# A change to a kernel

A Trainium2 kernel in raw Bass. Each change is traced through the code before it is run; then its result is given, and at the end why.

## The inputs

From the reference program:

~~~python
D_MODEL = 1024
BATCH = 1
SEQ = 256
DEPTH = 2
D_FF = 2816
FFN_HALF = 0.5
DN_HEAD_DIM = 128
DN_HEADS = D_MODEL // 128
DN_WIDTH = DN_HEADS * DN_HEAD_DIM
DN_CONV = 4
DN_CHUNK = 64
SB_HEAD_DIM = 128
SB_HEADS = D_MODEL // 128
SB_WIDTH = SB_HEADS * SB_HEAD_DIM
SB_BLOCK = 128
IN_SIZES = (3 * DN_WIDTH, DN_WIDTH, DN_HEADS, DN_HEADS, SB_WIDTH, SB_WIDTH, SB_WIDTH, D_MODEL, D_MODEL)
N_IN = 4 * DN_WIDTH + 2 * DN_HEADS + 3 * SB_WIDTH + 2 * D_MODEL
RMS_EPS = 1e-6
L2_EPS = 1e-6
CHUNK = 64
Q_BLOCK = 128
HEAD_DIM = 64
NORM_EPS = 1e-6
A_HEADS = 4
A_W = A_HEADS * HEAD_DIM
A_LEFT_CHUNKS = 8
A_MAX_REL = 128
B_HEADS = 4
B_Q_LORA = 256
B_KV_LORA = 128
B_NOPE = 64
B_ROPE = 32
B_V = 64
ROPE_THETA = 10000.0
C_HEADS = 4
C_W = C_HEADS * HEAD_DIM
FORGET_BIAS_MEAN = 3.0
CONV_CH = 256
CONV_K = 31
N_BRANCH = 4
BRANCH_W = 256
D_FF_2 = 4 * D_MODEL
IN_COLS = sum(IN_SPLITS)
_drawn_inputs = setup_inputs
def setup_inputs(seed=0):
    out = dict(first_inputs(seed))
    for name, value in second_inputs(seed + 1).items():
        if name != "x":
            out[name + "_2"] = value
    return out
def setup_inputs(seed=0):
    import zlib
    import numpy as np
    out = dict(_drawn_inputs(seed))
    spreads = {}
    factors = {'b_gate_2': 8.0,
     'rel_bias_2': 3.882,
     'g_q_lat_2': 8.0,
     'g_kv_lat_2': 7.959,
     'b_dw_2': 3.899,
     'g_conv_ln_2': 2.877,
     'b_conv_ln_2': 8.0}
    for name, (base, spread) in spreads.items():
        noise = np.random.default_rng([zlib.crc32(name.encode()), seed]).standard_normal(out[name].shape)
        drawn = base * np.exp(spread * noise) if base else spread * noise
        out[name] = __import__('jax').numpy.asarray(drawn.astype(out[name].dtype))
    for name, factor in factors.items():
        out[name] = (out[name] * factor).astype(out[name].dtype)
    return out
~~~

## The kernel

This version passes the check below. Parts that the changes do not touch are left out, as marked.

~~~python
import math
from contextlib import ExitStack
import concourse.bass as bass
from concourse import mybir
F32 = mybir.dt.float32
F32R = mybir.dt.float32r
I32 = mybir.dt.int32
ALU = mybir.AluOpType
ACT = mybir.ActivationFunctionType
AX = mybir.AxisListType
P = 128
D = 1024
T = 256
TT = T // P
KC = D // P
# ... lines 16 to 41 left out
    def __init__(self, sem, per, start=0):
        self.sem, self.per, self.start = sem, per, start
# ... lines 44 to 47 left out
def constants():
# ... lines 49 to 51 left out
    parts = {"ident": r == c, "ones": np.ones((P, P)), "le": r <= c, "ge": r >= c}
# ... lines 53 to 64 left out
def constants_2():
# ... lines 66 to 76 left out
    parts = {"ones2": np.ones((P, T)), "causal": np.where(r > c, MASKED, 0.0),
             "turn": turn, "freq": freq, "flip": r + c == P - 1,
             "even": i[:, None] % 32 == 0, "odd": i[:, None] % 32 == 1}
    at, where = 0, {}
    for name, a in parts.items():
        where[name] = (at, at + a.shape[1])
        at += a.shape[1]
    return where, np.concatenate([a.astype(np.float32) for a in parts.values()], axis=1)
CONST_AT, CONSTANTS = constants()
CONST2_AT, CONSTANTS2 = constants_2()
def hybrid_stack_kernel(nc, d, out):
    ctx = ExitStack()
    with ctx:
        def sb(name, shape, dt=F32):
            return ctx.enter_context(nc.sbuf_tensor(name, shape, dt))
        def sem(name):
            return ctx.enter_context(nc.semaphore(name))
        bank = [ctx.enter_context(nc.psum_tensor(f"bank{i}", [P, 512], F32)) for i in range(8)]
        raw = [sb(f"raw{s}", [P, UNIT]) for s in range(SLOTS)]
        whi = [sb(f"whi{s}", [P, UNIT], F32R) for s in range(SLOTS)]
        wlo = [sb(f"wlo{s}", [P, UNIT], F32R) for s in range(SLOTS)]
        x = sb("x", [P, TT, D])
        xhi = sb("xhi", [P, KC, T], F32R)
        xlo = sb("xlo", [P, KC, T], F32R)
        yhi = sb("yhi", [P, KC, T], F32R)
        ylo = sb("ylo", [P, KC, T], F32R)
        table = sb("table", [P, CONSTANTS.shape[1]])
        def const(name):
# ... lines 105 to 110 stand in the diff
        cols = sb("cols", [P, NV])
        conv_w = sb("conv_w", [P, DEPTH * 96])
        dt_bias = sb("dt_bias", [P, DEPTH * HEADS])
        a_log = sb("a_log", [P, DEPTH * HEADS])
        sumsq = sb("sumsq", [P, 4])
        lnv = sb("lnv", [P, TT])
        rstd = sb("rstd", [P, TT])
        arena = sb("arena", [P, ARENA])
        gate_bias = sb("gate_bias", [P, DEPTH * 32])
        dw = sb("dw", [P, DEPTH * 62])
        b_forget = sb("b_forget", [P, DEPTH * 4])
        rotary = sb("rotary", [96, 2 * T])
        rows = arena[:, 4096:4224]
        gate_rows = arena[0:DEPTH * 32, 4608:4736]
        dw_rows = arena[0:DEPTH * 62, 4736:4864]
        ext = arena[0:DEPTH * 4, 4864:5248]
        positions = arena[64:96, 5248:5504].bitcast(I32)
        angle, turns, angle_tmp = [arena[64:96, 5504 + i * 256:5760 + i * 256] for i in range(3)]
        bias_rows = nc.dram_tensor("bias_rows", [DEPTH * 4, 384], F32, kind="Internal")
        def bias_by_row(l):
            return bass.AP(tensor=bias_rows, offset=l * 4 * 384 + 1, ap=[[1, P], [384, 4], [1, T]])
        conv_rows = arena[0:96, 4352:4608].rearrange("p (l n) -> p l n", l=DEPTH)
        pre = [sb(f"pre{i}", [P, 2, T + 3]) for i in range(2)]
        small = sb("small", [P, 256])
        later_keys = sb("later_keys", [P, 384])
        ba_w = (sb("ba_raw", [P, KC, 16]), sb("ba_hi", [P, KC, 16], F32R), sb("ba_lo", [P, KC, 16], F32R))
# ... lines 137 to 139 left out
        hhi = [yhi[:, 2 * i:2 * i + 2, :] for i in range(2)]
        hlo = [ylo[:, 2 * i:2 * i + 2, :] for i in range(2)]
# ... lines 142 to 207 left out
        def split_hi(e, n):
# ... lines 209 to 211 left out
            e.activation(whi[s][:], raw[s][:], ACT.Copy).then_inc(hi_done[s], 1)
        def split_hi_half(e, n, i):
# ... lines 214 to 217 left out
            up = e.activation(whi[s][:, part], raw[s][:, part], ACT.Copy)
            if i:
                up.then_inc(hi_done[s], 1)
        def split_lo(e, n):
# ... lines 222 to 224 left out
            e.tensor_tensor(wlo[s][:], raw[s][:], whi[s][:].bitcast(F32), ALU.subtract).then_inc(lo_done[s], 1)
# ... lines 226 to 296 left out
        def rstd_act(e, j, between=None):
            e.wait_ge(x_early, 2 * j + 1)
            e.activation(xn[:, 0, :], x[:, 0, :], ACT.Square, accum_out=sumsq[:, 0:1]).then_inc(sumsq_done, 1)
# ... lines 300 to 304 left out
            e.activation(xn[:, 1, 0:512], x[:, 1, 0:512], ACT.Square, accum_out=sumsq[:, 1:2]).then_inc(sumsq_done, 1)
# ... lines 306 to 310 left out
            e.activation(xn[:, 1, 512:], x[:, 1, 512:], ACT.Square, accum_out=sumsq[:, 3:4]).then_inc(sumsq_done, 1)
# ... lines 312 to 319 left out
        def xhi_act(e, j, gain):
            for c in range(KC):
                e.wait_ge(xt_done, j * KC + (c + 1))
                e.activation(xhi[:, c, :], tp[c], ACT.Copy, scale=gain(c)).then_inc(xhi_done, 1)
# ... lines 324 to 331 left out
        def xlo_dve(e, j, gain):
            for c in range(KC):
                e.wait_ge(xhi_done, j * KC + (c + 1))
                e.scalar_tensor_tensor(xlo[:, c, :], tp[c], gain(c), xhi[:, c, :].bitcast(F32),
                                       ALU.mult, ALU.subtract).then_inc(xlo_done, 1)
# ... lines 337 to 427 left out
        def ffn1_act(e, l, r0, u0, j, f, gain):
# ... lines 429 to 452 left out
            def split_h(i):
# ... lines 454 to 457 left out
                e.activation(hhi[i % 2].rearrange("p c t -> p (c t)"), hbuf, ACT.Copy).then_inc(hhi_done, 1)
# ... lines 459 to 494 left out
        def ffn1_dve(e, l, r0, u0, j, f, gain):
# ... lines 496 to 508 left out
            def log_sigmoid_of_gate(i):
                n = f * FF1_BLOCKS + i
                e.wait_ge(ln_gate, n + 1)
                e.scalar_tensor_tensor(eg, gate_of(i)[:], 0.0, eg, ALU.min, ALU.subtract).then_inc(log_sigmoid, 1)
# ... lines 513 to 521 left out
            def split_h(i):
                e.wait_ge(hhi_done, f * FF1_BLOCKS + i + 1)
                e.tensor_tensor(hlo[i % 2].rearrange("p c t -> p (c t)"), hbuf,
                                hhi[i % 2].rearrange("p c t -> p (c t)").bitcast(F32), ALU.subtract).then_inc(hlo_done, 1)
            split_lo(e, unit(r0, u0 + 2))
            for i in range(FF1_BLOCKS):
                if i:
                    split_lo(e, unit(r0, u0 + 3 * i + 1))
                log_sigmoid_of_gate(i)
                split_lo(e, unit(r0, u0 + (3 * i + 2 if i else 3)))
                gate_h(i)
                if 0 < i < FF1_BLOCKS - 1:
                    split_lo(e, unit(r0, u0 + 3 * i + 3))
                split_h(i)
                if first and i == 0:
                    setup_dve(e)
            if first:
                tables_dve(e)
            split_lo(e, unit(r0, u0 + U_FFN1))
            border_dve(e, unit(r0, u0 + 32), 0.5, j)
        KINDS = ("q", "k", "v", "sq", "sk", "sv", "z")
        KIND_COL = (0, D, 2 * D, 4 * D + 16, 5 * D + 16, 6 * D + 16, 3 * D)
        GATE_A_COL, GATE_B_COL = 7 * D + 16, 8 * D + 16
        BA_COL = 4 * D
        IN1 = (("sk", 0), ("sq", 0), ("q", 0), ("sv", 0), ("sk", 1), ("q", 1), ("sq", 1), ("sv", 1), ("q", 2), ("sk", 2),
               ("sq", 2), ("q", 3), ("sv", 2), ("sk", 3), ("k", 0), ("sq", 3), ("sv", 3), ("k", 1), ("k", 2), ("z", 0),
               ("k", 3), ("z", 1), ("v", 0), ("z", 2), ("v", 1), ("z", 3), ("v", 2), ("v", 3))
        N1 = len(IN1)
        CONV = [n for n in range(N1) if IN1[n][0] in ("q", "k", "v")]
# ... lines 551 to 556 stand in the diff
        feat = [arena[:, k * 2048:(k + 1) * 2048].rearrange("p (h t) -> p h t", t=T) for k in (0, 1, 2, 4, 5)]
        qT, kT, vT, sqT, skT = feat
        zT = arena[:, 6144:8192].rearrange("p (h t) -> p h t", t=T)
        sv = arena[:, 12288:14336].rearrange("p (t n) -> p t n", t=TT)
# ... lines 561 to 566 stand in the diff
            a = 8192 + (j * GROUPS + g) * 512
            return arena[:, a:a + 512].rearrange("p (i n) -> p i n", i=4)
        Ab, Mb, Lb, Ub, Tb = [[dbuf(g, j) for g in range(GROUPS)] for j in range(5)]
        egb = [arena[:, 18464 + g * 256:18464 + (g + 1) * 256].rearrange("p (i n) -> p i n", i=2) for g in range(GROUPS)]
        T_blocks = arena[:, 16384:18432].rearrange("p (b c) -> p b c", c=BLK)
        M_blocks = arena[:, 10240:12288].rearrange("p (b c) -> p b c", c=BLK)
        small_l, small_t, small_o = [arena[:, a:a + n] for a, n in ((10240, 256), (10496, 256), (10752, 64))]
        quarter = [p[:, :, 3:3 + T] for p in pre]
        merged = arena[:, 8192:10240].rearrange("p (c t) -> p c t", t=T)
        sgms = [arena[:, a:a + 512].rearrange("p (h t) -> p h t", h=2) for a in (10240, 11264)]
        ba_turn = sg[0][0:16, 0:T]
        ytmp = arena[:, 10752:11264].rearrange("p (h t) -> p h t", h=2)
        ba, bt, bu, beta, gg, cum, ebg = [small[:, i * 32:(i + 1) * 32] for i in range(7)]
        ekd = small[:, 224:232]
        glast = small[:, 232:240]
        ba_raw, ba_hi, ba_lo = ba_w
        def ev(name, per):
            return Event(sem(name), per)
        ba_in = ev("ba_in", 1)
        V = {n: ev(n, p) for n, p in dict(
# ... lines 587 to 593 stand in the diff
            attn_done=4, m_ready=4, gathered=1, l_compact=1, t_first=1, t_outer=14, t_step=14, spread=4, scattered=4, t_kept_v=2,
            t_kept_s=2, m_product=12, w_kept=12, tu_product=16, tu_done=16,
            kv_turned=4, k_scaled=4, v_scaled=4, uw_product=4, u_kept=4, w_copied=4, s_product=4, s_kept=4,
            ws_product=4, v_new=4, q_decayed=4, od_product=4, od_squared=4, od_sum=4, od_ln=4, od_r=4, od_norm=4,
            od_gated=4, oa_hi=4, oa_lo=4,
            p_abs=8, p_exp=8, p_ln=8, p_min=8, p_sigmoid=8, p_scaled=8, p_merged=8, m_hi=4, m_lo=4).items()}
        V["ba_lo_done"].start = 1
        def mix1_unit(r0, u0, n):
            return unit(r0, u0 + n)
        def mix1_sync(e, l, r0, u0):
            w = d["w_in"]
            def columns(w, c):
                return w[l, :, c:c + 256].rearrange("(c p) n -> p c n", p=P)
            e.wait_ge(V["ba_lo_done"].sem, 1 + l)
            e.dma_start(ba_raw[:], w[l, :, BA_COL:BA_COL + 16].rearrange("(c p) n -> p c n", p=P)).then_inc(ba_in.sem, 16)
            for n in range(N1):
                kind, g = IN1[n]
                load_unit(e, unit(r0, u0 + n), columns(w, KIND_COL[KINDS.index(kind)] + g * 256), as_in, True)
            for k, (gc, wb) in enumerate(((GATE_B_COL, d["w_branch_b"]), (GATE_A_COL, d["w_branch_a"]))):
                for g in range(4):
                    n = N1 + 8 * k + 2 * g
                    load_unit(e, unit(r0, u0 + n), columns(w, gc + g * 256), as_in)
                    load_unit(e, unit(r0, u0 + n + 1), columns(wb, g * 256), as_in)
            for g in range(4):
                load_unit(e, unit(r0, u0 + 44 + g),
                          d["w_out"][l, g * 256:(g + 1) * 256, :].rearrange("(c p) n -> p c n", p=P), as_out)
# ... lines 620 to 631 left out
        def head_at(n, after):
            return HEAD_AT.index(n - after) if n - after in HEAD_AT else None
        def mix1_pe(e, l, r0, u0, j):
            norm_pe(e, j)
            e.wait_ge(*V["ba_hi_done"](l))
            e.wait_ge(*V["ba_lo_done"](l))
            for c in range(KC):
                chunk_ready(e, j, c)
                mm = product3(e, bank[4][0:16, 0:T], ba_hi[:, c, :], ba_lo[:, c, :], xhi[:, c, :], xlo[:, c, :],
                              c == 0, c == KC - 1)
            mm.then_inc(V["ba_product"].sem, 1)
            for n in range(N1 + TAIL):
                if n < N1:
                    if n >= 2:
                        kept_unit(e, l, n - 2)
                    if IN1[n][0] == "sv":
                        row_unit(e, unit(r0, u0 + n), bank[n % 2], xhi, xlo)
                    else:
                        feature_product(e, unit(r0, u0 + n), bank[n % 2], xhi, xlo)
                if n == 1:
                    e.wait_ge(*V["ba_copied"](l))
                    e.sem_inc(tensor_waited)
                    for t in range(TT):
                        mm = e.transpose(bank[4][:, t * 16:(t + 1) * 16], ba_turn[:, t * P:(t + 1) * P], ident[0:16, 0:16])
                    mm.then_inc(V["ba_turned"].sem, 1)
                if n == 4:
                    e.wait_ge(*V["g_done"](l))
# ... lines 659 to 668 stand in the diff
                    stick_out_pe(e, l, head_at(n, 2))
                if head_at(n, 0) is not None:
                    stick_scores_pe(e, l, head_at(n, 0))
            mix1_delta_pe(e, l, r0, u0)
            for n in range(2, PAIRS):
                pair_gate_pe(e, l, r0, u0, n)
                pair_branch_pe(e, l, r0, u0, n)
            e.wait_ge(*V["od_gated"](l, GROUPS - 1))
            part = [(xhi[:, 2 * g:2 * g + 2, :], xlo[:, 2 * g:2 * g + 2, :]) for g in range(4)]
            for g in range(2):
                e.wait_ge(*V["m_lo"](l, g))
                row_product(e, unit(r0, u0 + 44 + g), *part[g], g == 0)
            e.wait_ge(*V["m_lo"](l, 2))
            last_rows(e, unit(r0, u0 + 46), part[2], unit(r0, u0 + 47), part[3], lambda: e.wait_ge(*V["m_lo"](l, 3)))
        def pair_gate_pe(e, l, r0, u0, n):
            if n == 1:
                e.wait_ge(*V["l_done"](l, place(2)))
            elif 2 <= n < 4:
                e.wait_ge(*V["od_r"](l, 2 * n - 4))
            elif n >= 4:
                e.wait_ge(*V["p_scaled"](l, n - 2))
            feature_product(e, unit(r0, u0 + N1 + 2 * n), gate_bank(n), xhi, xlo)
        def pair_branch_pe(e, l, r0, u0, n):
            if n < 2:
                e.wait_ge(*V["l_done"](l, place(2 * n + 1)))
            elif n < 4:
# ... lines 695 to 697 left out
            feature_product(e, unit(r0, u0 + N1 + 2 * n + 1), branch_out_bank(n), yhi, ylo)
# ... lines 699 to 702 left out
        def kept_unit(e, l, n):
            if n in CONV:
                e.wait_ge(*V["pre_copied"](l, CONV.index(n)))
            else:
                e.wait_ge(*V["kept"](l, PLAIN.index(n)))
        def norm_input(e, l, n):
            if n in SILU:
                e.wait_ge(*V["silu"](l, SILU.index(n)))
            else:
                e.wait_ge(*V["kept"](l, PLAIN.index(n)))
# ... lines 713 to 715 left out
        def home(n):
            kind, g = IN1[n]
            return HOME[KINDS.index(kind)][:, 2 * g:2 * g + 2, :].rearrange("p h t -> p (h t)")
        def silu_log_act(e, l, n):
            m = SILU.index(n)
            if n in CONV:
                e.wait_ge(*V["tap"](l, CONV.index(n) * 4 + 3))
            else:
                e.wait_ge(*V["kept"](l, PLAIN.index(n)))
            if m >= 2:
                e.wait_ge(*V["silu"](l, m - 2))
            e.activation(sg[m % 2], home(n), ACT.Abs).then_inc(V["s_abs"].sem, 1)
# ... lines 728 to 731 left out
        def silu_exp_act(e, l, n):
            m = SILU.index(n)
            e.wait_ge(*V["s_min"](l, m))
            e.activation(sg[m % 2], sg[m % 2], ACT.Exp).then_inc(V["s_sigmoid"].sem, 1)
        def silu_min_dve(e, l, n):
            m = SILU.index(n)
            e.wait_ge(*V["s_ln"](l, m))
            e.scalar_tensor_tensor(sg[m % 2], home(n), 0.0, sg[m % 2], ALU.min, ALU.subtract).then_inc(V["s_min"].sem, 1)
        def silu_pool(e, l, n):
            m = SILU.index(n)
            e.wait_ge(*V["s_sigmoid"](l, m))
            e.tensor_tensor(home(n), home(n), sg[m % 2], ALU.mult).then_inc(V["silu"].sem, 1)
        def keep_unit_act(e, l, r0, u0, n):
            kind, g = IN1[n]
            wait_unit(e, r0, u0, n)
            if n in CONV:
                i = CONV.index(n)
                if i >= 2:
                    e.wait_ge(*V["tap"](l, (i - 2) * 4 + 3))
                e.activation(pre[i % 2][:, :, 3:3 + T], b2(n % 2), ACT.Copy).then_inc(V["pre_copied"].sem, 1)
            elif kind == "sv":
                e.activation(sv[:, :, g * 256:(g + 1) * 256], b2(n % 2), ACT.Copy).then_inc(V["kept"].sem, 1)
            else:
                e.activation(home(n), bank[n % 2][:], ACT.Copy).then_inc(V["kept"].sem, 1)
        def mix1_act(e, l, r0, u0, j):
            split_hi(e, unit(r0, u0))
# ... lines 758 to 763 stand in the diff
                    stick_softplus_act(e, l, head_at(n, 1))
                if n == N1 - 1:
                    keep_unit_act(e, l, r0, u0, n)
                if n + 2 <= N1 + 1:
                    split_hi(e, unit(r0, u0 + n + 2))
                if n == 0:
                    e.wait_ge(*V["ba_product"](l))
                    e.activation(ba_turn, bank[4][0:16, 0:T], ACT.Copy).then_inc(V["ba_copied"].sem, 1)
                if n - 1 in SILU and n < N1 - 1:
                    silu_log_act(e, l, n - 1)
                if head_at(n, 3) is not None:
                    stick_keep_act(e, l, head_at(n, 3))
                if n == 5:
                    small_act_2(e, l)
                if n < N1 - 1:
                    keep_unit_act(e, l, r0, u0, n)
                if n == N1 - 1:
                    silu_log_act(e, l, n - 1)
                if n == 2:
                    small_act_1(e, l)
                if head_at(n, 1) is not None:
                    stick_weights_act(e, l, head_at(n, 1))
                if n - 2 in NORM:
                    m = NORM.index(n - 2)
                    norm_input(e, l, n - 2)
# ... lines 789 to 794 stand in the diff
                    e.wait_ge(*V["square_sum"](l, m))
                    if m >= 2:
                        e.wait_ge(*V["normed"](l, m - 2))
                    e.activation(rr[m % 2], bank[2 + m % 2][:], ACT.Ln, bias=eps, scale=1.0 / P if kind[0] == "s" else 1.0)\
                     .then_inc(V["ln_sum"].sem, 1)
                    e.wait_ge(*V["ln_sum"](l, m))
                    bias = ln_scale if kind in ("q", "sq") else 0.0
                    e.activation(rr[m % 2], rr[m % 2], ACT.Exp, scale=-0.5, bias=bias).then_inc(V["rnorm"].sem, 1)
                if n - 1 in SILU and n < N1:
                    silu_exp_act(e, l, n - 1)
            mix1_delta_act(e, l, r0, u0)
            for n in range(2, PAIRS):
                for i in (0, 1):
                    m = N1 + 2 * n + i + 2
                    if N1 + 7 <= m < U_MIX1:
                        split_hi(e, unit(r0, u0 + m))
                    if i == 0:
                        pair_gate_act(e, l, r0, u0, n)
                    else:
                        pair_sigmoid_act(e, l, n)
                    if n == PAIRS - 1 and i == 0:
                        merged_hi_act(e, l, r0, u0, 0)
                if n == 3:
                    oa_act(e, l, r0, u0)
            for g in range(1, 4):
                merged_hi_act(e, l, r0, u0, g)
            split_hi(e, unit(r0, u0 + 46))
            split_hi(e, unit(r0, u0 + 47))
        def merged_hi_act(e, l, r0, u0, g):
            e.wait_ge(*V["p_merged"](l, 4 + g))
            wait_unit(e, r0, u0, 42)
            e.activation(xhi[:, 2 * g:2 * g + 2, :], merged[:, 2 * g:2 * g + 2, :], ACT.Copy).then_inc(V["m_hi"].sem, 1)
        def merged_lo_dve(e, l, g):
            e.wait_ge(*V["m_hi"](l, g))
            e.tensor_tensor(xlo[:, 2 * g:2 * g + 2, :], merged[:, 2 * g:2 * g + 2, :],
                            xhi[:, 2 * g:2 * g + 2, :].bitcast(F32), ALU.subtract).then_inc(V["m_lo"].sem, 1)
# ... lines 831 to 849 left out
        def oa_act(e, l, r0, u0):
            wait_unit(e, r0, u0, N1 + 7)
            for g in range(GROUPS):
                e.wait_ge(*V["od_gated"](l, g))
                e.activation(yhi[:, 2 * g:2 * g + 2, :], qT[:, 2 * g:2 * g + 2, :], ACT.Copy).then_inc(V["oa_hi"].sem, 1)
        def mix1_dve(e, l, r0, u0, j):
            e.wait_ge(*V["ba_hi_done"](l))
            e.tensor_tensor(ba_lo[:], ba_raw[:], ba_hi[:].bitcast(F32), ALU.subtract).then_inc(V["ba_lo_done"].sem, 1)
            xlo_dve(e, j, lambda c: col("mix_norm", l, c))
            split_lo(e, unit(r0, u0 + 1))
            for n in range(N1 + TAIL):
                if n - 5 in NORM:
                    m = NORM.index(n - 5)
                    kind, g = IN1[n - 5]
                    e.wait_ge(*V["rnorm"](l, m))
                    h = home(n - 5)
                    if kind in ("q", "k"):
                        e.tensor_tensor(h, h, rr[m % 2], ALU.mult).then_inc(V["normed"].sem, 1)
                    else:
                        e.scalar_tensor_tensor(h, h, col("sb_q_norm" if kind == "sq" else "sb_k_norm", l), rr[m % 2],
                                               ALU.mult, ALU.mult).then_inc(V["normed"].sem, 1)
# ... lines 871 to 884 left out
                if n in CONV:
                    kind, g = IN1[n]
                    i, k = CONV.index(n), KINDS.index(kind)
# ... lines 888 to 908 left out
            for n in range(2, PAIRS):
# ... lines 910 to 920 left out
                if n == 3:
                    for g in range(GROUPS):
                        e.wait_ge(*V["oa_hi"](l, g))
                        e.tensor_tensor(ylo[:, 2 * g:2 * g + 2, :], qT[:, 2 * g:2 * g + 2, :],
                                        yhi[:, 2 * g:2 * g + 2, :].bitcast(F32), ALU.subtract).then_inc(V["oa_lo"].sem, 1)
# ... lines 926 to 933 left out
        def pair_min_dve(e, l, n):
            e.wait_ge(*V["p_ln"](l, n))
            e.scalar_tensor_tensor(gate_home(n), halves_of(gate_bank(n)), 0.0, gate_home(n), ALU.min, ALU.subtract)\
# ... lines 937 to 958 left out
        def small_act_1(e, l):
            e.wait_ge(*V["ba_turned"](l))
            e.activation(ba, bank[4][:, 0:32], ACT.Copy).then_inc(V["ba_kept"].sem, 1)
# ... lines 962 to 988 left out
        def small_act_2(e, l):
            e.wait_ge(*V["cum_product"](l))
            e.activation(cum[:, 0:16], bank[7][:, 0:16], ACT.Copy).then_inc(V["cum_kept"].sem, 1)
# ... lines 992 to 996 left out
        def stick_scores_pe(e, l, h):
            zb = bank[4 + h % 2]
            for kind in ("sq", "sk"):
                e.wait_ge(*V["normed"](l, NORM.index(IN1.index((kind, h // 2)))))
# ... lines 1001 to 1005 left out
        def stick_sums_pe(e, l, g):
# ... lines 1007 to 1010 left out
            e.matmul(R[:, 128:256], ones, sp[:, 256:384], start=False, stop=True, skip_group_check=True)
            e.matmul(R[:, 256:384], ge, sp[:, 256:384], start=True, stop=True, skip_group_check=True)\
             .then_inc(V["r_product"].sem, 1)
        def stick_out_pe(e, l, g):
            w = att[g % 2][2]
            e.wait_ge(*V["w_exp"](l, g))
            e.wait_ge(*V["kept"](l, PLAIN.index(IN1.index(("sv", g // 2)))))
# ... lines 1018 to 1022 left out
            e.matmul(o[:, 0:256], sv[:, 0, g * P:(g + 1) * P], w[:, 0:256], start=True, stop=False,
                     skip_group_check=True)
            e.matmul(o[:, 128:256], sv[:, 1, g * P:(g + 1) * P], w[:, 256:384], start=False, stop=True,
                     skip_group_check=True).then_inc(V["o_product"].sem, 1)
        def stick_masked_dve(e, l, h):
            if l == 0 and h == 0:
                e.wait_ge(consts, CONSTS + 2)
            e.wait_ge(*V["z_product"](l, h))
            if h >= 2:
                e.wait_ge(*V["w_exp"](l, h - 2))
            e.tensor_tensor(att[h % 2][0], bank[4 + h % 2][:, 0:384], later_keys[:], ALU.add).then_inc(V["z_kept"].sem, 1)
        def stick_softplus_act(e, l, h):
            z, sp, w = att[h % 2]
            e.wait_ge(*V["z_kept"](l, h))
            if h >= 2:
                e.wait_ge(*V["r_product"](l, h - 2))
            e.activation(sp, z, ACT.Abs).then_inc(V["z_abs"].sem, 1)
            e.wait_ge(*V["z_abs"](l, h))
            e.activation(sp, sp, ACT.Exp, scale=-1.0).then_inc(V["z_exp"].sem, 1)
            e.wait_ge(*V["z_exp"](l, h))
            e.activation(sp, sp, ACT.Ln, bias=one).then_inc(V["z_ln"].sem, 1)
        def stick_weights_act(e, l, g):
            z, sp, w = att[g % 2]
            e.wait_ge(*V["z_minus"](l, g))
            if g >= 2:
                e.wait_ge(*V["o_product"](l, g - 2))
# ... lines 1049 to 1054 stand in the diff
            e.wait_ge(*V["z_ln"](l, h))
            e.scalar_tensor_tensor(sp, z, 0.0, sp, ALU.max, ALU.add).then_inc(V["softplus"].sem, 1)
        def stick_minus_dve(e, l, g):
            z, sp, w = att[g % 2]
            e.wait_ge(*V["r_product"](l, g))
            e.tensor_tensor(z, z, bank[4 + g % 2][:, 0:384], ALU.subtract).then_inc(V["z_minus"].sem, 1)
        def stick_keep_dve(e, l, g):
            e.wait_ge(*V["o_hi"](l, g))
            e.tensor_tensor(ylo[:, g, :], bank[6 + g % 2][:, 0:256], yhi[:, g, :].bitcast(F32), ALU.subtract)\
             .then_inc(V["o_lo"].sem, 1)
        def finish_waits(e):
            e.sem_inc(pool_waited)
        def tile_col(a, g, i):
            c = (i % 2) * 8 + 2 * g + i // 2
            return a[:, c:c + 1]
        def halves(a, s, both):
            b = 1 << s
            return a.rearrange("p (k o b) -> p k o b", o=2, b=b) if both else a.rearrange("p (k b) -> p k b", b=b)
        def kk_pe(e, g):
            for i in range(4):
                h, t = 2 * g + i // 2, i % 2 * P
                mm = e.matmul(b4(4 + g)[:, i, :], kT[:, h, t:t + P], kT[:, h, t:t + P], start=True, stop=True)
            mm.then_inc(V["kk"].sem, 1)
        KK_ORDER = (1, 2, 3, 0)
        def place(g):
            return KK_ORDER.index(g)
        def mix1_delta_pe(e, l, r0, u0):
# ... lines 1082 to 1090 left out
            e.wait_ge(*V["normed"](l, len(NORM) - 1))
# ... lines 1092 to 1185 left out
            for g in range(GROUPS):
                e.wait_ge(*V["od_squared"](l, g))
                e.matmul(bank[4 + g][:], ones, Mb[g].rearrange("p i n -> p (i n)"), start=True, stop=True)\
# ... lines 1189 to 1195 left out
        def mix1_delta_act(e, l, r0, u0):
# ... lines 1197 to 1217 left out
            e.activation(small_l, bank[0][:, 0:256], ACT.Copy).then_inc(V["l_compact"].sem, 1)
            split_hi(e, unit(r0, u0 + N1 + 4))
            pair_gate_act(e, l, r0, u0, 1)
            for b in (2, 3):
                e.wait_ge(*V["scattered"](l, b))
                e.activation(T_blocks[:, :, 4 * b:4 * b + 4], b4(b).rearrange("p c k -> p k c"), ACT.Copy)\
# ... lines 1224 to 1227 left out
            for g in range(GROUPS):
                e.wait_ge(*V["kv_turned"](l, g))
                e.wait_ge(*V["ebg_done"](l))
                for i in range(4):
                    e.activation(Mb[g][:, i, :], b4(g)[:, i, :], ACT.Copy, scale=tile_col(ebg, g, i))
                e.wait_ge(*V["ekd_done"](l, g))
                for hh in range(2):
                    up = e.activation(vT[:, 2 * g, hh * P:(hh + 1) * P], b4(g)[:, 2 * hh, :], ACT.Copy,
                                      scale=ekd[:, 2 * g + hh:2 * g + hh + 1])
                up.then_inc(V["k_scaled"].sem, 1)
            for g in range(GROUPS):
                e.wait_ge(*V["uw_product"](l, g))
                e.activation(kT[:, 2 * g, :], bank[4 + g][:, 0:256], ACT.Copy).then_inc(V["w_copied"].sem, 1)
            for g in range(GROUPS):
                e.wait_ge(*V["s_product"](l, g))
                e.activation(kT[:, 2 * g + 1, :], bank[4 + g][:, 256:512], ACT.Copy).then_inc(V["s_kept"].sem, 1)
            for g in range(GROUPS):
                e.wait_ge(*V["od_product"](l, g))
                e.activation(flat(Mb[g]), bank[g][:], ACT.Square).then_inc(V["od_squared"].sem, 1)
# ... lines 1247 to 1256 left out
        def blocks_dve(e, l):
            L, Tc = [a.rearrange("p (c r) -> p c r", c=BLK) for a in (small_l, small_t)]
            e.wait_ge(*V["l_compact"](l))
            e.tensor_tensor(small_t, const("eye"), small_l, ALU.subtract).then_inc(V["t_first"].sem, 1)
            e.wait_ge(*V["t_first"](l))
            for j in range(1, BLK - 1):
# ... lines 1263 to 1269 left out
                e.tensor_tensor(Tc[:, 0:j, j + 1:BLK], Tc[:, 0:j, j + 1:BLK], o, ALU.subtract).then_inc(V["t_step"].sem, 1)
# ... lines 1271 to 1278 left out
        def mix1_delta_dve(e, l, r0, u0):
            def keep_last(g):
                e.wait_ge(*V["g_rows"](l, g))
                e.wait_ge(*V["x_abs"](l, g))
                for hh in range(2):
                    up = e.tensor_tensor(glast[:, 2 * g + hh:2 * g + hh + 1], b4(g)[:, 2 * hh, P - 1:P],
                                         tile_col(cum, g, 2 * hh), ALU.subtract)
# ... lines 1286 to 1317 left out
            for s in range(LOW, LEVELS):
# ... lines 1319 to 1322 left out
                for g in range(GROUPS):
                    e.wait_ge(*V["tu_product"](l, (s - LOW) * 4 + 4 + g))
                    if s < LEVELS - 1:
                        t = pairs(Tb[g], s)[:, :, :, 0, :]
                        e.tensor_tensor(t, t, packed(b4(4 + g), s), ALU.subtract)
                    u = pairs(Ub[g], s)[:, :, :, 1, :]
                    e.tensor_tensor(u, u, packed(b4(g), s), ALU.subtract).then_inc(V["tu_done"].sem, 1)
                if s < LEVELS - 1:
                    split_lo(e, unit(r0, u0 + N1 + 1 + s))
            for g in range(GROUPS):
                e.wait_ge(*V["kv_turned"](l, g))
                for i in range(4):
                    up = e.tensor_scalar(Tb[g][:, i, :], b4(4 + g)[:, i, :], tile_col(beta, g, i), None, ALU.mult)
                up.then_inc(V["v_scaled"].sem, 1)
            for g in range(GROUPS):
                e.wait_ge(*V["uw_product"](l, g))
                e.tensor_copy(flat(Lb[g]), bank[g][:]).then_inc(V["u_kept"].sem, 1)
            for g in range(GROUPS):
                e.wait_ge(*V["ws_product"](l, g))
                e.wait_ge(*V["u_kept"](l, g))
                e.tensor_tensor(vT[:, 2 * g + 1, :].rearrange("p (h n) -> p h n", h=2), Lb[g][:, 1:4:2, :],
                                b4(4 + g)[:, 0:2, :], ALU.subtract).then_inc(V["v_new"].sem, 1)
            for g in range(GROUPS):
                e.wait_ge(*V["od_r"](l, g))
                o = qT[:, 2 * g:2 * g + 2, :].rearrange("p h t -> p (h t)")
                e.scalar_tensor_tensor(o, bank[g][:], col("dn_out_norm", l), flat(Tb[g]), ALU.mult, ALU.mult)\
                 .then_inc(V["od_norm"].sem, 1)
        def mix1_pool(e, l):
            def mask_decay(g):
                e.wait_ge(*V["decay"](l, g))
                e.tensor_tensor(Ab[g], Mb[g], le.unsqueeze(1).to_broadcast([P, 4, P]), ALU.mult)\
                 .then_inc(V["a_mask"].sem, 1)
# ... lines 1355 to 1360 stand in the diff
                if g == 3:
                    mask_decay(g)
                e.wait_ge(*V["l_done"](l, place(g)))
                e.wait_ge(*V["a_mask"](l, g))
                finish_waits(e)
                e.tensor_tensor(Mb[g], Lb[g], const("below").unsqueeze(1).to_broadcast([P, 4, P]), ALU.mult)\
                 .then_inc(V["m_ready"].sem, 1)
            silu_pool(e, l, N1 - 1)
            for g in range(GROUPS):
                e.wait_ge(*V["egb_done"](l, g))
                e.wait_ge(*V["qk"](l, g))
                q2 = qT[:, 2 * g:2 * g + 2, P:T]
                e.tensor_tensor(q2, q2, egb[g], ALU.mult).then_inc(V["q_decayed"].sem, 1)
            for g in range(GROUPS):
                e.wait_ge(*V["od_norm"](l, g))
                o = qT[:, 2 * g:2 * g + 2, :]
                e.tensor_tensor(o, o, zT[:, 2 * g:2 * g + 2, :], ALU.mult).then_inc(V["od_gated"].sem, 1)
        IN2 = ("bq", "bkv", "dval", "dgate", "aq", "ak", "av", "cq", "ck", "cv")
        IN2_COL = {"aq": 0, "ak": 256, "av": 512, "bq": 768, "bkv": 1024, "cq": 1184, "ck": 1440, "cv": 1696,
                   "dval": 1956, "dgate": 2212}
        CF_COL = 1952
        G2, B2, O2 = 10, 26, 30
        HD = 64
        H2 = 4
        ATT = 12
# ... lines 1386 to 1484 left out
        def sums_pe(e, l):
# ... lines 1486 to 1488 left out
            e.matmul(bank[4][:, P:T], forget[:, 0, :], ones, start=True, stop=False)
# ... lines 1490 to 1517 left out
        def mix2_pe(e, l, r0, u0, j):
# ... lines 1519 to 1526 left out
            for n in range(B2):
# ... lines 1528 to 1551 left out
                if n == 2:
                    e.wait_ge(*W["lat_sq"](l, 1))
                    e.wait_ge(*W["cf_kept"](l))
                    e.matmul(bank[2][:, 0:T], ones, lat_sq[0][:, 0:T], start=True, stop=False)
                    e.matmul(bank[2][:, 0:T], ones, lat_sq[0][:, T:2 * T], start=False, stop=True)
                    e.matmul(bank[2][:, T:2 * T], ones, lat_sq[1][:, 0:T], start=True, stop=True).then_inc(W["lat_sum"].sem, 1)
# ... lines 1558 to 1575 left out
                if n == MEAN_AT:
                    e.wait_ge(*W["tap"](l, CONV_K - 1))
                    e.wait_ge(*W["rope_done"](l, 1))
                    e.matmul(bank[4][:, 0:T], ones, cy[:, 0:T], start=True, stop=False)
                    e.matmul(bank[4][:, 0:T], ones, cy[:, T:2 * T], start=False, stop=True).then_inc(W["mean"].sem, 1)
                if n == MEAN_AT + 2:
                    e.wait_ge(*W["c_sq"](l))
                    e.matmul(bank[4][:, 0:T], ones, csq[:, 0:T], start=True, stop=False)
                    e.matmul(bank[4][:, 0:T], ones, csq[:, T:2 * T], start=False, stop=True).then_inc(W["c_var"].sem, 1)
            for q in range(4):
                s, _ = unit(r0, u0 + B2 + q)
                split_ready(e, unit(r0, u0 + B2 + q))
                for n in range(4):
# ... lines 1589 to 1600 left out
                    for b in range(2):
                        for c in range(2):
                            k = 2 * n + c
                            mm = product3(e, o[:, b * T:(b + 1) * T], as_in(whi[s])[:, k, b * P:(b + 1) * P],
                                          as_in(wlo[s])[:, k, b * P:(b + 1) * P], yhi[:, k, :], ylo[:, k, :],
# ... lines 1606 to 1670 left out
                     skip_group_check=True).then_inc(W["o_product"].sem, 1)
# ... lines 1672 to 1679 left out
        def mix2_act(e, l, r0, u0, j):
            split_hi(e, unit(r0, u0))
            e.wait_ge(small_in, l * 64 + 64)
            e.activation(cf_hi, cf_raw, ACT.Copy).then_inc(W["cf_hi"].sem, 1)
            norm_act(e, j, lambda c: col("g_mix_2", l, c), unit(r0, u0 + 1))
            for n in range(O2 + 2):
# ... lines 1686 to 1688 left out
                if g >= 0:
# ... lines 1690 to 1692 left out
                    e.activation(xhi[:, 2 * g:2 * g + 2, :], merged2[:, 2 * g:2 * g + 2, :], ACT.Copy)\
# ... lines 1694 to 1696 left out
                if n == 0:
                    e.wait_ge(*W["cf_product"](l))
                    e.activation(cf_turn, bank[4][0:H2, 0:T], ACT.Copy).then_inc(W["cf_copied"].sem, 1)
                if n == 2:
                    e.wait_ge(*W["cf_turned"](l))
                    e.activation(cfy, bank[2][:, 0:8], ACT.Copy).then_inc(W["cf_kept"].sem, 1)
                    e.wait_ge(*W["kept"](l, 1))
                    e.activation(lat_sq[0], bqlat.rearrange("p c t -> p (c t)"), ACT.Square).then_inc(W["lat_sq"].sem, 1)
                    e.activation(lat_sq[1][:, 0:T], bkv[:, 0, :], ACT.Square).then_inc(W["lat_sq"].sem, 1)
# ... lines 1706 to 1715 left out
                if i is not None:
# ... lines 1717 to 1719 left out
                    e.activation(PTb[i % 2], bank[2][:, 0:384], ACT.Copy).then_inc(W["pt_kept"].sem, 1)
# ... lines 1721 to 1731 left out
                if p is not None:
                    e.wait_ge(*W["o_product"](l, 2 * p + 1))
                    e.activation(yhi[:, p, :], value2(2 * p)[:, 0:T], ACT.Copy).then_inc(W["o_hi"].sem, 1)
# ... lines 1735 to 1754 left out
                if n == MEAN_AT + 2:
                    e.wait_ge(*W["centred"](l))
                    e.activation(csq, cy, ACT.Square).then_inc(W["c_sq"].sem, 1)
# ... lines 1758 to 1772 left out
                if n == MEAN_AT + 6:
                    e.wait_ge(*W["c_out"](l))
                    e.activation(yhi[:, 6:8, :].rearrange("p c t -> p (c t)"), cy, ACT.Copy).then_inc(W["c_hi"].sem, 1)
# ... lines 1776 to 1783 left out
        def keep_unit2_act(e, l, r0, u0, n):
# ... lines 1785 to 1793 left out
            elif IN2[n] == "dval":
                e.wait_ge(*W["pads"](l))
                e.activation(dpad[:, :, CONV_K - 1:], b2(n % 2), ACT.Copy).then_inc(W["kept"].sem, 1)
            elif IN2[n] == "dgate":
                e.activation(dgate, src, ACT.Copy).then_inc(W["kept"].sem, 1)
            else:
                dst = KEEP2[IN2[n]].rearrange("p c t -> p (c t)")
                e.activation(dst, src, ACT.Copy, scale=0.125 if IN2[n] in ("aq", "cq") else 1.0).then_inc(W["kept"].sem, 1)
        def keep_up_act(e, l):
            e.wait_ge(*W["up_product"](l, 0))
            for i in range(2):
                up = e.activation(bqh[0:96, 2 * i:2 * i + 2, :],
                                  bank[3 + i][0:96, :].rearrange("p (h t) -> p h t", h=2), ACT.Copy)
# ... lines 1807 to 1809 left out
            for i in range(2):
                up = e.activation(bkh[0:HD, 2 * i:2 * i + 2, :],
                                  bank[5 + i][0:HD, :].rearrange("p (h t) -> p h t", h=2), ACT.Copy)
            up.then_inc(W["up_kept"].sem, 1)
            e.wait_ge(*W["v_product"](l))
            e.activation(bv.rearrange("p t n -> p (t n)"), bank[7][:], ACT.Copy).then_inc(W["v_kept"].sem, 1)
# ... lines 1816 to 1838 left out
        def mix2_dve(e, l, r0, u0, j):
            e.wait_ge(*W["cf_hi"](l))
            e.tensor_tensor(cf_lo, cf_raw, cf_hi.bitcast(F32), ALU.subtract).then_inc(W["cf_lo"].sem, 1)
# ... lines 1842 to 1844 left out
            for n in range(O2 + 2):
                k = chain(n, 1)
                if k is not None:
                    e.wait_ge(*W["g_ln"](l, k))
                    e.scalar_tensor_tensor(gates[:, k, :], gates[:, k, :], 0.0, gtmp[k % 2], ALU.min, ALU.subtract)\
# ... lines 1850 to 1875 left out
                if p is not None:
                    e.wait_ge(*W["o_hi"](l, p))
                    e.tensor_tensor(ylo[:, p, :], value2(2 * p)[:, 0:T], yhi[:, p, :].bitcast(F32), ALU.subtract)\
# ... lines 1879 to 1882 left out
                if g >= 0:
                    e.wait_ge(*W["m_hi"](l, g))
                    e.tensor_tensor(xlo[:, 2 * g:2 * g + 2, :], merged2[:, 2 * g:2 * g + 2, :],
                                    xhi[:, 2 * g:2 * g + 2, :].bitcast(F32), ALU.subtract).then_inc(W["m_lo"].sem, 1)
# ... lines 1887 to 1900 left out
                if n == 5:
                    e.wait_ge(*W["cf_ln"](l))
                    e.scalar_tensor_tensor(lf, cfy, 0.0, cfe, ALU.min, ALU.subtract).then_inc(W["lf"].sem, 1)
                    e.wait_ge(*W["d_ln"](l))
                    e.scalar_tensor_tensor(rtmp2, dgate, 0.0, rtmp2, ALU.min, ALU.subtract).then_inc(W["d_min"].sem, 1)
# ... lines 1906 to 1928 left out
                if n == MEAN_AT + 5:
                    e.wait_ge(*W["c_l"](l))
                    e.scalar_tensor_tensor(csq, cy, 0.0, csq, ALU.min, ALU.subtract).then_inc(W["c_min"].sem, 1)
                if n == MEAN_AT + 6:
                    e.wait_ge(*W["c_hi"](l))
                    e.tensor_tensor(ylo[:, 6:8, :].rearrange("p c t -> p (c t)"), cy,
                                    yhi[:, 6:8, :].rearrange("p c t -> p (c t)").bitcast(F32), ALU.subtract)\
# ... lines 1936 to 1971 left out
        def mix2_pool(e, l, j):
            e.wait_ge(x_new, 1 + j)
            finish_waits(e)
# ... lines 1975 to 1977 left out
            finish_waits(e)
# ... lines 1979 to 1981 left out
            finish_waits(e)
# ... lines 1983 to 1985 left out
            finish_waits(e)
# ... lines 1987 to 1991 left out
            finish_waits(e)
# ... lines 1993 to 1996 left out
            for q in range(4):
                m = merged2[:, 2 * q:2 * q + 2, :].rearrange("p c t -> p (c t)")
                for n in range(1, 4):
# ... lines 2000 to 2002 left out
                    finish_waits(e)
# ... lines 2004 to 2038 left out
        def ffn2_act(e, l, r0, u0, j):
            split_hi(e, unit(r0, u0))
            norm_act(e, j, lambda c: col("g_ffn_2", l, c), unit(r0, u0 + 1))
            def square(i):
# ... lines 2043 to 2045 left out
                e.activation(hbuf, eg, ACT.Square).then_inc(W["square"].sem, 1)
            def split_h(i):
# ... lines 2048 to 2051 left out
                e.activation(hhi[i % 2].rearrange("p c t -> p (c t)"), hbuf, ACT.Copy).then_inc(W["h_hi"].sem, 1)
# ... lines 2053 to 2060 left out
        def ffn2_dve(e, l, r0, u0, j):
# ... lines 2062 to 2069 left out
            def split_h(i):
                e.wait_ge(*W["h_hi"](l, i))
                e.tensor_tensor(hlo[i % 2].rearrange("p c t -> p (c t)"), hbuf,
                                hhi[i % 2].rearrange("p c t -> p (c t)").bitcast(F32), ALU.subtract)\
# ... lines 2074 to 2116 left out
        def _(e):
# ... lines 2118 to 2127 left out
            finish_waits(e)
# ... lines 2129 to 2204 left out
~~~

## The check

Each version is built for the chip and then run in the instruction-level simulator with its race detector on. The run must end, and the outputs must be finite and agree with the reference within bounds. A version can fail by a data race, a semaphore race, a deadlock, NaN or inf, wrong values, a read of memory that it has not written, or a refusal by the build. The simulator fills memory that was never written with NaN and refuses most reads of bytes that still belong to an earlier tile.

## Change 1, to the kernel above

~~~diff
--- before.py
+++ after.py
@@ -105,6 +105,7 @@
             a, b = CONST_AT[name]
             return table[:, a:b]
         ident, ones, le, ge = const("ident"), const("ones"), const("le"), const("ge")
+        ones_r = sb("ones_r", [P, P], F32R)
         const_cols = sb("const_cols", [P, 4])
         eps, one, ln_scale, half_pi = [const_cols[:, i:i + 1] for i in range(4)]
         NV = 104
@@ -551,6 +552,7 @@
         PLAIN = [n for n in range(N1) if n not in CONV]
         SILU = [n for n in range(N1) if IN1[n][0] in ("q", "k", "v", "z")]
         NORM = [n for n in range(N1) if IN1[n][0] in ("q", "k", "sq", "sk")]
+        ROUNDED = 12
         HEAD_AT = (6, 8, 11, 13, 15, 17, 20, 22)
         TAIL = 2
         PAIRS = 8
@@ -561,6 +563,8 @@
         HOME = [qT, kT, vT, sqT, skT, None, zT]
         sg = [arena[:, 14336 + i * 512:14848 + i * 512] for i in range(2)]
         sqr = [arena[:, 15360 + i * 512:15872 + i * 512] for i in range(2)]
+        sqh = [yhi[:, 4 + 2 * i:6 + 2 * i, :].rearrange("p c t -> p (c t)") for i in range(2)]
+        sql = [ylo[:, 4 + 2 * i:6 + 2 * i, :].rearrange("p c t -> p (c t)") for i in range(2)]
         rr = [arena[:, 16384 + i * 512:16896 + i * 512] for i in range(2)]
         att = [[arena[:, 17408 + (i * 3 + j) * 384:17792 + (i * 3 + j) * 384] for j in range(3)] for i in range(2)]
         def dbuf(g, j):
@@ -587,7 +591,7 @@
             ba_hi_done=1, ba_lo_done=1, ba_product=1, ba_copied=1, ba_turned=1, ba_kept=1, exp_b=1, one_b=1, beta_done=1, a_shift=1, abs_a=1,
             exp_a=1, ln_a=1, softplus_a=1, exp_alog=1, g_done=1, cum_product=1, cum_kept=1, exp_cum=1, ebg_done=1,
             pre_copied=12, tap=48, kept=16, s_abs=16, s_exp=16, s_ln=16, s_min=16, s_sigmoid=16, silu=16,
-            squared=16, square_sum=16, ln_sum=16, rnorm=16, normed=16,
+            squared=16, square_hi=ROUNDED, square_lo=ROUNDED, ones_rounded=1, square_sum=16, ln_sum=16, rnorm=16, normed=16,
             z_product=8, z_kept=8, z_abs=8, z_exp=8, z_ln=8, softplus=8, r_product=8, z_minus=8,
             w_exp=8, o_product=8, o_hi=8, o_lo=8,
             g_rows=4, x_abs=4, glast_kept=4, ekd_done=4, egb_done=4, kk=4, qk=4, decay=4, a_mask=4, l_done=4,
@@ -659,10 +663,20 @@
                     e.matmul(bank[7][:, 0:16], le, gg[:, 0:16], start=True, stop=True).then_inc(V["cum_product"].sem, 1)
                 if n - 3 in NORM:
                     m = NORM.index(n - 3)
+                    if l == 0 and m == 0:
+                        e.wait_ge(*V["ones_rounded"](l))
                     e.wait_ge(*V["squared"](l, m))
+                    if m < ROUNDED:
+                        e.wait_ge(*V["square_hi"](l, m))
+                        e.wait_ge(*V["square_lo"](l, m))
                     if m >= 2:
                         e.wait_ge(*V["ln_sum"](l, m - 2))
-                    e.matmul(bank[2 + m % 2][:], ones, sqr[m % 2], start=True, stop=True).then_inc(V["square_sum"].sem, 1)
+                    if m < ROUNDED:
+                        e.matmul(bank[2 + m % 2][:], ones_r[:], sqh[m % 2], start=True, stop=False)
+                        mm = e.matmul(bank[2 + m % 2][:], ones_r[:], sql[m % 2], start=False, stop=True)
+                    else:
+                        mm = e.matmul(bank[2 + m % 2][:], ones, sqr[m % 2], start=True, stop=True)
+                    mm.then_inc(V["square_sum"].sem, 1)
                 if head_at(n, 1) is not None:
                     stick_sums_pe(e, l, head_at(n, 1))
                 if head_at(n, 2) is not None:
@@ -758,6 +772,7 @@
             e.wait_ge(ba_in.sem, l * 16 + 16)
             e.wait_ge(multiplied[(u0 - 4) % SLOTS], r0 + (u0 - 4) // SLOTS + 1)
             e.activation(ba_hi[:], ba_raw[:], ACT.Copy).then_inc(V["ba_hi_done"].sem, 1)
+            e.activation(ones_r[:], ones, ACT.Copy).then_inc(V["ones_rounded"].sem, 1)
             norm_act(e, j, lambda c: col("mix_norm", l, c), unit(r0, u0 + 1))
             for n in range(N1 + TAIL):
                 if head_at(n, 1) is not None:
@@ -789,6 +804,8 @@
                     if m >= 2:
                         e.wait_ge(*V["square_sum"](l, m - 2))
                     e.activation(sqr[m % 2], home(n - 2), ACT.Square).then_inc(V["squared"].sem, 1)
+                    if m < ROUNDED:
+                        e.activation(sqh[m % 2], home(n - 2), ACT.Square).then_inc(V["square_hi"].sem, 1)
                 if n - 4 in NORM:
                     m = NORM.index(n - 4)
                     kind, g = IN1[n - 4]
@@ -1049,6 +1066,8 @@
             e.activation(w, z, ACT.Exp).then_inc(V["w_exp"].sem, 1)
         def stick_keep_act(e, l, g):
             e.wait_ge(*V["o_product"](l, g))
+            if g == 4:
+                e.wait_ge(*V["square_sum"](l, ROUNDED - 1))
             e.activation(yhi[:, g, :], bank[6 + g % 2][:, 0:256], ACT.Copy).then_inc(V["o_hi"].sem, 1)
         def stick_softplus_dve(e, l, h):
             z, sp, w = att[h % 2]
@@ -1355,6 +1374,13 @@
             for n in range(N1 + TAIL):
                 if n - 1 in SILU and n < N1:
                     silu_pool(e, l, n - 1)
+                if n - 2 in NORM[:ROUNDED]:
+                    m = NORM.index(n - 2)
+                    e.wait_ge(*V["squared"](l, m))
+                    e.wait_ge(*V["square_hi"](l, m))
+                    finish_waits(e)
+                    e.tensor_tensor(sql[m % 2], sqr[m % 2], sqh[m % 2].bitcast(F32), ALU.subtract)\
+                     .then_inc(V["square_lo"].sem, 1)
             for g in (0, 1, 2):
                 mask_decay(g)
             for g in KK_ORDER:
~~~

### Trace

1. Hunks in order.
   - `ones_r`, an F32R SBUF tensor [128,128], 512 B per partition.
   - `ROUNDED = 12`.
   - `sqh` and `sql`: chunks 4:6 and 6:8 of `yhi` and `ylo`, each flattened to [128,512].
   - Three events: `square_hi` (12), `square_lo` (12), `ones_rounded` (1).
   - PE: for m < 12 the column sum becomes two F32R matmuls into bank 2 or 3.
   - ACT: writes `ones_r`; adds a second Square into `sqh`.
   - ACT `stick_keep_act`: extra wait at g == 4.
   - Pool: subtracts `sqh` from `sqr` into `sql`.

2. Which units are rounded? From `IN1`, NORM = 0,1,2,4,5,6,8,9,10,11,13,14,15,17,18,20, which is 16 units, agreeing with `squared=16`. The first 12 end at unit 14, so m = 11 is unit 14. ACT squares it at n = 16, Pool subtracts at n = 16, PE sums at n = 17. Both new counters receive 12 increments per layer, as declared.

3. Operand forms. `yhi[:, 4:6, :]` is two adjacent rows of 256, so 512 contiguous columns. A matmul of 512 fp32 outputs fills one 2 KiB bank. Both operands, `ones_r[:]` and `sqh` or `sql`, are F32R. ACT already writes F32R in `split_hi`, so its rounding is established. Pool writes `sql` as F32R from SBUF inputs only and touches no PSUM. The residual of a rounded square is short, so a rounded write of it loses little. The first matmul has `start=True, stop=False`, the second `start=False, stop=True`, on the same region with nothing else from PE between them. The group is sound, and 1.0 in `ones_r` is exact.

4. Who writes `ones_r` before its first read? ACT does, right after `ba_hi`. PE at l = 0, m = 0 waits `ones_rounded` for 1. At l = 1 PE has no such wait, but it waits `squared(1, 0)`, incremented by a later ACT instruction. The PSUM page of the Trainium skill states that the ScalarE queue is strict FIFO, so the `squared` increment follows the rewrite. Is the l = 1 rewrite ordered after PE's layer 0 reads? ACT has waited on `multiplied[...]` of an earlier unit (`u0 - 4`, in the preceding ffn), which PE raises long after those sums. Ordered.

5. Is `ones` loaded when ACT reads it? It lies in `table`. No wait for that DMA on ACT is printed. ACT has however waited `xt_done` in `xhi_act` during the first ffn. Those increments come from PE's transposes, whose source of `ident` is the same table. PE's own wait on `table_in` is left out, so only the chain through a passing read of `table` is visible; no printed line shows a fault.

6. Reuse of the two buffers. For m = 2 ACT waits `square_sum(0)` before writing `sqr[0]` and `sqh[0]`. PE raised that after waiting `square_lo(0)`, so Pool's reads of `sqr[0]` and `sqh[0]` had finished. The same wait covers `sql[0]`, since Pool rewrites it only after `squared(2)`. In the middle, m = 7 waits `square_sum(5)`, same shape. At m = 12 ACT writes `sqr[0]` after `square_sum(10)`, which again implies `square_lo(10)`. PE then reads `sqr` directly after `squared(12)`.

7. Does the second Square see unnormalised data? DVE multiplies `home` in place only after `rnorm(m)`, from ACT at n - 4. ACT's two reads are at n - 2, earlier in its queue. Closed.

8. Chunks 4..7 of `yhi` and `ylo` are also stick outputs. `stick_keep_act` writes `yhi[:, g, :]` for g = head number. Heads 0..3 use chunks 0..3, outside the scratch. Head 4 has HEAD_AT = 15, so ACT keeps it at n = 18, after all square_hi writes (the last at n = 16). The new wait `square_sum(11)` puts it after PE's last read of `sqh[1]` and, PE being in order, of `sqh[0]`. Heads 5..7 follow in the ACT queue. `stick_keep_dve` writes `ylo[:, 4, :]` after `o_hi(4)`, so it inherits the order behind PE's reads and Pool's writes of `sql`.

9. Earlier owners of those chunks. `hhi` and `hlo` cover chunks 0..3 only. In layer 1 the earlier readers are the branch products of mix1 in layer 0, followed by two whole ffns and the residual chain that ACT waits on before this mix. Pool's `sql` write comes after `squared`, hence after that chain. The scratch needs no previous contents, so nothing unwritten is read.

10. Could the loops deadlock? PE at N waits `square_lo` of unit N-3, from Pool trip N-1. Pool trip N-1 first runs `silu_pool(N-2)`, which waits the end of ACT trip N-1. That ACT trip needs PE products up to N-1, `o_product` from PE trip N-2, `r_product` from trip N-1 and `square_sum` of unit N-5 from trip N-2. All precede PE trip N. With N = 5: PE needs Pool trip 4, Pool needs ACT trip 4, ACT needs PE trips up to 4. ACT trip N also waits `silu(N-2)`, which Pool issues at the head of trip N-1, ahead of its `squared` and `square_hi` waits. ACT n = 18 waits PE trip 17, which needs Pool trip 16 and ACT trip 16. No cycle. The DVE lines for silu and taps are partly left out, but they feed ACT trips that already needed them.

11. Does Pool's subtract race across cores? Each Q7 handles its own partitions in and out, and both operands come from ACT behind waits. `finish_waits(e)` sits between the two waits and the subtract, as elsewhere on Pool. Bank 2 or 3: PE waits `ln_sum(m-2)` before restarting the bank, as before, so ACT's read of the bank is complete.

12. Resources. `ones_r` adds 512 B per partition and three semaphores are added. Neither total can be formed, since `SLOTS`, `ARENA` and the other semaphore names are left out.

13. Weighing: no printed line gives a fault. The riskiest new access is the scratch in `yhi`/`ylo` chunks 4..7 against head 4's output, closed by `e.wait_ge(*V["square_sum"](l, ROUNDED - 1))` under `g == 4`. The remaining doubt is the unseen space and semaphore budget. The forecast is that the version passes.

Verdict before the run: it passes the check (chance of passing: 82 in 100).

### Result

The version passed the check. It also gave the right result on a Trainium2 chip.

## Why change 1 passed

A near version failed with a data race:

~~~text
RaceCondition: Single-core race (core 0)
WRITE(yhi) without proper synchronization with prior op READ(yhi) which is PE instruction #2358, but this WRITE is only synchronized with PE instructions through #2309.
Prior Instruction I-12188 :  PE Matmult wait:S[ln_sum]>=11 out=[dt.float32@bank2_set:[[512, 128], [1, 512]]] in=[dt.float32r@yhi_set+1024:[[2048, 128], [1, 512]], dt.float32r@ones_r_set:[[128, 128], [1, 128]]] start_tensor_calc=True stop_tensor_calc=False tile_size=(128, 128) tile_position=(0, 0) 
[cut]
~~~

From that version to this one (the hunks that bear on the fault; one other is left out):

~~~diff
--- before.py
+++ after.py
@@ -553,4 +553,5 @@
         SILU = [n for n in range(N1) if IN1[n][0] in ("q", "k", "v", "z")]
         NORM = [n for n in range(N1) if IN1[n][0] in ("q", "k", "sq", "sk")]
+        ROUNDED = 12
         HEAD_AT = (6, 8, 11, 13, 15, 17, 20, 22)
         TAIL = 2
@@ -665,10 +666,16 @@
                     if l == 0 and m == 0:
                         e.wait_ge(*V["ones_rounded"](l))
-                    e.wait_ge(*V["square_hi"](l, m))
-                    e.wait_ge(*V["square_lo"](l, m))
+                    e.wait_ge(*V["squared"](l, m))
+                    if m < ROUNDED:
+                        e.wait_ge(*V["square_hi"](l, m))
+                        e.wait_ge(*V["square_lo"](l, m))
                     if m >= 2:
                         e.wait_ge(*V["ln_sum"](l, m - 2))
-                    e.matmul(bank[2 + m % 2][:], ones_r[:], sqh[m % 2], start=True, stop=False)
-                    e.matmul(bank[2 + m % 2][:], ones_r[:], sql[m % 2], start=False, stop=True).then_inc(V["square_sum"].sem, 1)
+                    if m < ROUNDED:
+                        e.matmul(bank[2 + m % 2][:], ones_r[:], sqh[m % 2], start=True, stop=False)
+                        mm = e.matmul(bank[2 + m % 2][:], ones_r[:], sql[m % 2], start=False, stop=True)
+                    else:
+                        mm = e.matmul(bank[2 + m % 2][:], ones, sqr[m % 2], start=True, stop=True)
+                    mm.then_inc(V["square_sum"].sem, 1)
                 if head_at(n, 1) is not None:
                     stick_sums_pe(e, l, head_at(n, 1))
@@ -798,5 +805,6 @@
                         e.wait_ge(*V["square_sum"](l, m - 2))
                     e.activation(sqr[m % 2], home(n - 2), ACT.Square).then_inc(V["squared"].sem, 1)
-                    e.activation(sqh[m % 2], home(n - 2), ACT.Square).then_inc(V["square_hi"].sem, 1)
+                    if m < ROUNDED:
+                        e.activation(sqh[m % 2], home(n - 2), ACT.Square).then_inc(V["square_hi"].sem, 1)
                 if n - 4 in NORM:
                     m = NORM.index(n - 4)
@@ -1059,4 +1067,6 @@
         def stick_keep_act(e, l, g):
             e.wait_ge(*V["o_product"](l, g))
+            if g == 4:
+                e.wait_ge(*V["square_sum"](l, ROUNDED - 1))
             e.activation(yhi[:, g, :], bank[6 + g % 2][:, 0:256], ACT.Copy).then_inc(V["o_hi"].sem, 1)
         def stick_softplus_dve(e, l, h):
@@ -1365,5 +1375,5 @@
                 if n - 1 in SILU and n < N1:
                     silu_pool(e, l, n - 1)
-                if n - 2 in NORM:
+                if n - 2 in NORM[:ROUNDED]:
                     m = NORM.index(n - 2)
                     e.wait_ge(*V["squared"](l, m))
~~~

Rounded squares borrow `yhi` chunks 4 to 7, the home of stick heads 4 to 7. ACT keeps head 4 at n = 18. With `ROUNDED = 12` the last rounded sum is m = 11, unit 14. ACT squares it at n = 16 and PE sums it at n = 17. Later squares use only `sqr`, so no scratch access remains.

The near version rounded all 16. Its message names an F32R read of `yhi_set+1024` into bank 2 with `ln_sum>=11`: `sqh[0]`, layer 0, m = 12, unit 15, summed by PE at n = 18. The writer's line is not named; likely it is head 4's `e.activation(yhi[:, g, :], ...)` in ACT trip 18. Its own wait is `o_product(4)`, and the `z_kept(5)` wait earlier in that trip also reaches only PE trip 17, while the read is in PE trip 18. The deciding rule comes from the message: the write must be ordered after that read.

The differing lines `if m < ROUNDED` and `NORM[:ROUNDED]` remove that read and the later scratch writes. The cutoff carries the weight: PE issues sum 11 before `stick_out_pe` for head 4 in the same trip, and the Trainium skill's TensorE page says matmuls complete in program order. Thus `o_product(4)` already covers `square_sum(11)`, and the new wait states that order explicitly.

The trace in hindsight. The forecast was right. Step 8 decided it, with step 2's counts: last rounded square at n = 16, sum at n = 17, head 4 kept at n = 18. Recounted, these hold. 

Step 13 credits the `square_sum` wait; the wait does give the order, but `o_product(4)` gave it already, and the cutoff is what removes the near version's fault.

Steps 5 and 9 rested partly on left-out lines (the constants' load, the residual chain), and step 12 left space and semaphore totals open. The simulator pass settles these for the build and the check; the separate chip run gave the right result.

To carry over. When scratch is placed in a buffer that later outputs fill in stages, find the loop trip of the last scratch read and of the first output write, and check that the output's wait reaches that read and that no scratch write follows.
